# A change to a kernel

A Trainium2 kernel in Tile. Each change is traced through the code before it is run; then its result is given, and at the end why.

## The inputs

From the reference program:

~~~python
D_MODEL = 1024
BATCH = 1
SEQ = 512
DEPTH = 2
DA_HEADS = 4
DA_QK_DIM = 64
DA_V_DIM = 2 * DA_QK_DIM
DA_ROT_DIM = DA_QK_DIM // 4
ROPE_THETA = 500000.0
Q_BLOCK = 128
RET_HEADS = 4
RET_QK_DIM = 32
RET_V_DIM = 2 * RET_QK_DIM
RET_THETA = 10000.0
RET_CHUNK = 128
POOL_GROUPS = 4
POOL_DIM = 64
POOL_WINDOWS = (2, 4, 8, 16)
DA_WIDTH = DA_HEADS * DA_V_DIM
RET_WIDTH = RET_HEADS * RET_V_DIM
POOL_WIDTH = POOL_GROUPS * POOL_DIM
MIX_WIDTH = DA_WIDTH + RET_WIDTH + POOL_WIDTH
SPLIT_SIZES = (DA_HEADS * 2 * DA_QK_DIM, DA_HEADS * 2 * DA_QK_DIM, DA_WIDTH,
               RET_HEADS * RET_QK_DIM, RET_HEADS * RET_QK_DIM, RET_WIDTH, RET_WIDTH,
               POOL_WIDTH)
IN_WIDTH = 2560
D_FF = 2816
CONV_WIDTH = 3
EPS = 1e-6
N_META = 16
GRID_W = 64
GLA_HEADS = 4
GLA_DK = 64
GLA_DV = 128
GLA_KEY = GLA_HEADS * GLA_DK
GLA_VAL = GLA_HEADS * GLA_DV
GLA_RANK = 16
GLA_TAU = 16.0
CHUNK = 64
ATT_HEADS = 8
ATT_KV_HEADS = 2
HEAD_DIM = 64
ATT_Q = ATT_HEADS * HEAD_DIM
def setup_inputs(seed=0):
    out = dict(first_inputs(seed))
    for name, value in second_inputs(seed + 1).items():
        if name != "x":
            out[name + "_2"] = value
    return out
def setup_inputs(seed=0):
    import zlib
    import numpy as np
    out = dict(_drawn_inputs(seed))
    spreads = {}
    factors = {'meta_tokens_2': 3.312,
     'norm_gains_2': 4.562,
     'gla_b2_2': 5.688,
     'gla_gn_2': 8.0,
     'q_norm_2': 8.0,
     'k_norm_2': 8.0,
     'b_merge_2': 8.0,
     'final_norm_2': 2.731}
    for name, (base, spread) in spreads.items():
        noise = np.random.default_rng([zlib.crc32(name.encode()), seed]).standard_normal(out[name].shape)
        drawn = base * np.exp(spread * noise) if base else spread * noise
        out[name] = __import__('jax').numpy.asarray(drawn.astype(out[name].dtype))
    for name, factor in factors.items():
        out[name] = (out[name] * factor).astype(out[name].dtype)
    return out
~~~

## The kernel

This version passes the check below. Parts that the changes do not touch are left out, as marked.

~~~python
import math
from contextlib import ExitStack
import numpy as np
import concourse.bacc as bacc
import concourse.bass as bass
import concourse.tile as tile
from concourse import mybir
from concourse._compat import with_exitstack
from concourse.bass_utils import run_bass_kernel_spmd
F32 = mybir.dt.float32
F32R = mybir.dt.float32r
BF16 = mybir.dt.bfloat16
# ... lines 13 to 15 left out
AX = mybir.AxisListType
PSUM = bass.MemoryType.PSUM
D = 1024
NX = 512
NMETA = 16
T2 = NX + NMETA
NK = 8
DFF = 2816
NF = DFF // 128
L = 2
EPS = 1e-6
LAM_INIT = [0.8 - 0.6 * math.exp(-0.3 * l) for l in range(L)]
V1 = 213
V2 = 48
SW8 = [i + 8 if i < 8 else (i - 8 if i < 16 else i) for i in range(32)]
SW16 = [(i + 16) % 32 for i in range(32)]
NSLOT = 62
FA = (1.5, 0.8), (1.5, 0.8)
FQ = 4.0, 4.0
LAG = 2
PO = ()
PR = 0
NO = 2
NR = 5
FRL = 1.5
FRN = 2.0
VG = 3
RG = 9
FG = (2.5, 1.0)
# ... lines 45 to 50 stand in the diff
VQ = 1
UO = ((0, 1, 2, 3),) * 3 + ((3, 2, 1, 0),)
FD = (1.3, 1.3, 1.3, 1.3, 1.3, 1.3)
MID = 4
class Net:
    def __init__(self, ctx, tc, d):
        nc = self.nc = tc.nc
        self.tc = tc
        self.d = d
        self.n = 0
        self.xp = ctx.enter_context(tc.tile_pool(name="xp", bufs=1))
        self.cp = ctx.enter_context(tc.tile_pool(name="cp", bufs=1))
        self.sp = ctx.enter_context(tc.tile_pool(name="sp", bufs=NSLOT))
        self.mp = ctx.enter_context(tc.tile_pool(name="mp", bufs=24))
        self.qp = ctx.enter_context(tc.tile_pool(name="qp", bufs=8))
        self.wp = ctx.enter_context(tc.tile_pool(name="wp", bufs=4))
        self.pstack = ctx.enter_context(ExitStack())
        self.block = 0
        self.filler = iter(())
# ... lines 70 to 75 stand in the diff
        self.xt = [self.xp.tile([128, T2], F32, name=f"xt{k}") for k in range(NK)]
        nc.scalar.dma_start(self.v1[:, : 2 * V1], d["vec1"])
        nc.gpsimd.dma_start(self.cst, d["cst"])
        nc.scalar.dma_start(self.v2, d["vec2"])
        self.pre = []
        self.ident = self.cst[:, 0:128]
        self.c1024 = self.cst[:, 128:129]
        self.c128 = self.cst[:, 129:130]
        self.hm64 = self.cst[:, 130:132]
    def begin(self, srcs, T, g):
        nc = self.nc
        ws = [self.wtiles() for _ in srcs]
        c = slice(0, T)
        xs = []
        for k in range(0, NK, 2):
            for i, ((raw, _, _), s) in enumerate(zip(ws, srcs)):
                o = 128 * k % WU
                nc.sync.dma_start(raw[128 * k // WU][:, o : o + 256], s[:, 128 * k : 128 * k + 256])
                if i == 0:
                    nc.sync.dma_start(self.xt[k][:, :NX], self.d["x"][k])
            nc.sync.dma_start(self.xt[k + 1][:, :NX], self.d["x"][k + 1])
        for k in range(NK):
            nc.gpsimd.dma_start(self.xt[k][:, NX:T2], self.d["meta"][k])
        for k in range(0, NK, 2):
            u, c2 = 128 * k // WU, slice(128 * k % WU, 128 * k % WU + 256)
            for w in ws[:1]:
                self.wsplit(*(t[u] for t in w), c2)
            xs.append(self.xsplit(k, g(k), c))
            for w in ws[1:]:
                self.wsplit(*(t[u] for t in w), c2)
            xs.append(self.xsplit(k + 1, g(k + 1), c))
        self.pre = [w[1:] for w in ws]
        for k in range(NK):
            self.sumsq(k, self.xt[k][:, c], c)
        return xs
    def nm(self, s):
        self.n += 1
        return f"{s}_{self.n}"
    def slot(self, name, dt=F32):
# ... lines 115 to 130 left out
    def P(self, name):
        return self.psP.tile([128, 2, 512], F32, tag="P", name=self.nm(name))
    def S(self, name):
        return self.psS.tile([128, 512], F32, tag="S", name=self.nm(name))
# ... lines 135 to 138 left out
    @staticmethod
    def flat(p):
        return p.rearrange("p a b -> p (a b)")[:, 256 : 256 + T2]
    def fill(self, us):
        while us > 0:
            c = next(self.filler, None)
            if c is None:
                return
            us -= c
    def need(self, *keys):
        for k in keys:
            while k not in self.got:
                if next(self.filler, None) is None and k not in self.got:
                    raise KeyError(k)
        r = [self.got.pop(k) for k in keys]
        return r if len(r) > 1 else r[0]
    def drain(self):
        for _ in self.filler:
            pass
    def table(self, f, r):
        self.nc.scalar.activation(self.small("tab")[:1, :1], r[:1, :1], f, scale=0.0)
    def wload(self, src):
        if self.pre:
            return self.pre.pop(0)
        w = []
        for c in range(0, src.shape[-1], WU):
            n = min(WU, src.shape[-1] - c)
            raw, hi, lo = (self.wtile(t) for t in ("raw", "whi", "wlo"))
            self.nc.sync.dma_start(raw[:, :n], src[:, c : c + n])
            self.wsplit(raw, hi, lo, slice(0, n))
            w.append((hi, lo))
        return tuple(zip(*w))
    def wtiles(self):
        return tuple([self.wtile(t) for _ in range(1024 // WU)] for t in ("raw", "whi", "wlo"))
    def wtile(self, n):
        return self.wp.tile([128, WU], F32 if n in ("raw", "sum") else F32R, tag=n, name=self.nm(n), bufs=WB[n])
    @staticmethod
# ... lines 176 to 183 stand in the diff
        h = self.slot(name + "h", F32R)
        l = self.slot(name + "l", F32R)
        nc.scalar.activation(h[:, :T], a, AF.Copy)
        nc.vector.tensor_tensor(out=l[:, :T], in0=a, in1=h[:, :T], op=ALU.subtract)
        return h, l
    def mm(self, *a, **k):
# ... lines 190 to 195 stand in the diff
        whole = T == NX and len(halves) == 2
        for i, (a, b) in enumerate(((wh, xh), (wh, xl), (wl, xh))):
            st, sp = first and i == 0, last and i == 2
            lh = self.wcol(a, wc, M)
            if whole:
                self.mm(ps[:M, :], lhsT=lh, rhs=b[:, :NX], start=st, stop=sp)
                continue
            for h in halves:
                c = slice(0, 256) if h == 0 else slice(256, T)
                if T == NX:
                    o = ps[:M, c]
                else:
                    o = ps[:M, 0, 256:512] if h == 0 else ps[:M, 1, 0 : T - 256]
                self.mm(o, lhsT=lh, rhs=b[:, c], start=st, stop=sp)
    def outs(self, n, T, name="g", tag=None):
        if self.block == 1:
            ps = [(tag or self.A)(name) for _ in range(n)]
            return [(p, p) for p in ps]
        ps = [self.P(name) for _ in range(n)]
        return [(p[:, 0, :], p[:, 0, :]) if T == NX else (p, self.flat(p)) for p in ps]
    def group(self, srcs, xs, T, ps, halves=((0, 1),), r=None):
        ws = [self.wload(c) for c in srcs]
        rb = None
        for hv in halves:
            for k in range(NK):
                for w, o in zip(ws, ps):
                    self.mm3(o[0], w, k * 128, xs[k], T, k == 0, k == NK - 1, halves=hv)
                if r is not None and hv is halves[-1] and k == MID:
                    rb = self.stats2(r, T)
        return rb
    def job(self, key, srcs, xs, T, evac, M=128):
        us = (6 * 0.113 if T == T2 else 3 * 0.216)
        res = []
        for i, src in enumerate(srcs):
            w = self.wload(src)
            p = self.outs(1, T, tag=self.block == 1 and self.F)[0]
            for k in range(NK):
                self.mm3(p[0], w, k * M, xs[k], T, k == 0, k == NK - 1, M)
                yield us
            res.append(evac(i, p[1]))
        self.got[key] = res[0] if len(res) == 1 else res
    def xsplit(self, k, g, c=slice(0, NX), dst=None):
        if g is None:
            return None
        nc = self.nc
        x = self.xt[k][:, c]
        h, l = dst or (self.slot("xh", F32R), self.slot("xl", F32R))
        nc.scalar.activation(h[:, c], x, AF.Copy, scale=g)
        nc.vector.scalar_tensor_tensor(out=l[:, c], in0=x, scalar=g, in1=h[:, c], op0=ALU.mult, op1=ALU.subtract)
        return h, l
    def sumsq(self, k, src, c):
        nc = self.nc
        if k == 0:
            if c.start == 0:
                self.acc = self.slot("acc")
            nc.scalar.activation(self.acc[:, c], src, AF.Square)
        else:
            sq = self.slot("sq")
            nc.scalar.activation(sq[:, c], src, AF.Square)
            nc.vector.tensor_tensor(out=self.acc[:, c], in0=self.acc[:, c], in1=sq[:, c], op=ALU.add)
    def finish(self, k, T, g):
        c = slice(0, T)
        r = self.xsplit(k, g(k), c)
        self.sumsq(k, self.xt[k][:, c], c)
        if self.forms is not None and NK // 2 <= k < NK - 1:
            self.form(k - NK // 2, T, g)
        return r
    def form(self, k, T, g):
        nc = self.nc
        a, b = slice(0, T // 2), slice(T // 2, T)
        x1, x2 = self.xt[k], self.xt[k + NK // 2]
        g1, g2 = g(k), g(k + NK // 2)
        t, u, v = self.slot("tt"), self.slot("tu"), self.slot("tv")
        stt = lambda o, i, s, j: nc.vector.scalar_tensor_tensor(
            out=o, in0=i, scalar=s, in1=j, op0=ALU.mult, op1=ALU.subtract
        )
        nc.scalar.activation(t[:, a], x1[:, a], AF.Copy, scale=g1)
        stt(u[:, a], x1[:, b], g1, t[:, a])
        stt(v[:, a], x2[:, b], g2, u[:, a])
        nc.vector.tensor_tensor(out=u[:, b], in0=v[:, a], in1=t[:, a], op=ALU.subtract)
        stt(v[:, b], x2[:, a], g2, v[:, a])
        self.forms.append((self.split(u[:, :T], "fu"), self.split(v[:, :T], "fv")))
    def compact(self, sq, blocks, col, ps, off=0, stride=1):
# ... lines 279 to 284 left out
    def rsqrt(self, ps, blocks, w, f=None, scale=None):
# ... lines 286 to 288 left out
        m0 = 4 * w
        t = self.small("rs_t")
        if meta:
            nc.gpsimd.memset(t[:, m0:n], 1.0)
        parts = [(128, blocks[0], min(blocks[-1] + 1, 4))] + ([(NMETA, 4, 5)] if meta else [])
        for p, b0, b1 in parts:
            o, i = t[:p, w * b0 : w * b1], ps[:p, w * b0 : w * b1]
            if f is not None:
# ... lines 297 to 300 left out
            if scale is None:
                nc.vector.tensor_scalar(out=o, in0=i, scalar1=EPS, scalar2=None, op0=ALU.add)
            else:
                nc.vector.tensor_scalar(out=o, in0=i, scalar1=scale, scalar2=EPS, op0=ALU.mult, op1=ALU.add)
# ... lines 305 to 309 left out
        nc.vector.tensor_scalar(
            out=y.bitcast(I32), in0=a.bitcast(I32), scalar1=-1, scalar2=0x5F3759DF, op0=ALU.mult, op1=ALU.add
# ... lines 312 to 314 left out
        nc.vector.scalar_tensor_tensor(out=b, in0=a, scalar=-10.0 / 3, in1=a, op0=ALU.add, op1=ALU.mult)
        nc.vector.scalar_tensor_tensor(out=y, in0=b, scalar=5.0, in1=y, op0=ALU.add, op1=ALU.mult)
        nc.vector.scalar_tensor_tensor(out=a, in0=y, scalar=-0.5 * 0.375**3, in1=y, op0=ALU.mult, op1=ALU.mult)
        nc.vector.tensor_tensor(out=a, in0=a, in1=t, op=ALU.mult)
        nc.vector.scalar_tensor_tensor(out=y, in0=a, scalar=1.5 * 0.375, in1=y, op0=ALU.add, op1=ALU.mult)
# ... lines 320 to 333 left out
    def bc_ps(self, T):
        return self.S("bc") if T == NX else self.flat(self.P("bc"))
    def stats(self, T):
        ps = self.S("ssq")
# ... lines 338 to 340 left out
    def stats2(self, r, T):
        rb = self.slot("rbc")
        for bl in (range(4),) if T == NX else (range(4), (4,)):
            bc = self.S("bc")
# ... lines 345 to 347 left out
            self.nc.scalar.copy(rb[:, t0 : t0 + n], bc[:, :n])
        return rb
    def mul_r(self, ps, rb, name):
        T = ps.shape[-1]
        t = self.slot(name)
        self.nc.vector.tensor_tensor(out=t[:, :T], in0=ps, in1=rb[:, :T], op=ALU.mult)
        return t
    def rope(self, t, C, Sn, mask, T, name, pool=None):
# ... lines 356 to 359 left out
        (pool or nc.vector).tensor_tensor(out=o[:, :T], in0=t[:, :T], in1=C[:, :T], op=ALU.mult)
        nc.vector.tensor_tensor(out=s[:, :T], in0=s[:, :T], in1=Sn[:, :T], op=ALU.mult)
        nc.vector.tensor_tensor(out=o[:, :T], in0=o[:, :T], in1=s[:, :T], op=ALU.add)
        return o
    def load(self, name, src, n):
        t = self.slot(name)
        self.nc.gpsimd.dma_start(t[: src.shape[0], :n], src)
# ... lines 367 to 369 left out
    def evac_y(self, m, ps, c, gcol, y=None):
# ... lines 371 to 373 left out
        nc.scalar.activation(y[:, c], ps, AF.Copy, scale=gcol(m))
        return y
    def out1(self, srcs, ks, ins, ys, gcol, next_g, tn):
        nc = self.nc
        m0 = NK - len(srcs)
        ws = [[self.wload(s) for s in src] for src in srcs]
        ps = [[self.A("oh") for _ in srcs] for _ in range(2)]
        H = (slice(0, 256), slice(256, NX))
        rb = self.slot("rbp")
        for hf in range(2):
            c = H[hf]
            bl = (2 * hf, 2 * hf + 1)
            for i in range(len(srcs)):
                for n, (wi, col, k) in enumerate(ks):
                    self.mm3(
                        ps[hf][i], ws[i][wi], col, ins[k], NX, n == 0, n == len(ks) - 1, halves=(hf,)
# ... lines 390 to 392 left out
                self.evac_y(m0 + i, ps[hf][i][:, c], c, gcol, ys[m0 + i])
            pss = self.S("ssy")
            self.compact(self.acc, bl, self.c1024, pss)
            r = self.rsqrt(pss, bl, 1)
            bc = self.S("bcy")
            self.bcast(r, bl, bc)
            nc.scalar.copy(rb[:, c], bc[:, c])
        for hf in range(2):
            c = H[hf]
            cn = slice(256, tn) if hf else c
            if hf == 0:
                xs = []
            for k in range(NK):
                nc.vector.tensor_tensor(out=ys[k][:, c], in0=ys[k][:, c], in1=rb[:, c], op=ALU.mult)
                nc.vector.tensor_tensor(out=self.xt[k][:, c], in0=self.xt[k][:, c], in1=ys[k][:, c], op=ALU.add)
                if hf == 0:
                    xs.append((self.slot("xh", F32R), self.slot("xl", F32R)))
                self.xsplit(k, next_g(k), cn, xs[k])
# ... lines 411 to 413 left out
    def mixer1(self, l, xs):
        nc, d = self.nc, self.d
        wi = d["w_in"]
        T = NX
# ... lines 418 to 430 left out
        ps = self.outs(3, T)
        r = self.stats(NX)
        hv = ((0, 1),) if l == 0 else ((0,), (1,))
        rb = self.group([wi[l, 0], wi[l, 1], wi[l, 4]], xs, T, ps[:3], halves=hv, r=r)
# ... lines 435 to 524 left out
        def pool_half(i, p):
# ... lines 526 to 528 left out
            cur, sh, lo = u, 1, 0
            sums = []
            for _ in range(2 * i + 2):
                lo = lo + sh
# ... lines 533 to 536 left out
                cur, sh = s, sh * 2
# ... lines 538 to 565 left out
        pend = []
# ... lines 567 to 654 left out
        def s1(h, i):
# ... lines 656 to 660 left out
            qb = slice(n - 128, n)
            st = self.small("dst")
            scs = []
            for m in range(2):
                a = slice(64 * m, 64 * m + 64)
# ... lines 666 to 670 left out
                nc.vector.reduce_max(out=st[:, m : m + 1], in_=sc[:, :n], axis=AX.X)
            return st, scs
        def sB(h, i, st, scs):
# ... lines 674 to 677 left out
            p = [self.slot("dp") for _ in range(2)]
            for m in range(2):
                nc.scalar.activation(
                    p[m][:, :n], scs[m][:, :n], AF.Exp, scale=r8[:, i : i + 1], bias=st[:, 2 + m : 3 + m],
# ... lines 682 to 687 left out
            nc.vector.scalar_tensor_tensor(
                out=p[0][:, :n], in0=p[1][:, :n], scalar=st[:, 8:9], in1=p[0][:, :n], op0=ALU.mult, op1=ALU.add
# ... lines 690 to 692 left out
        def s2(h, i, p):
            n = 128 * (i + 1)
            tr = self.S("dtr")
# ... lines 696 to 698 left out
        def sD(h, i, tr):
            n = 128 * (i + 1)
            at = self.slot("dat")
            nc.scalar.copy(at[:, :n], tr[:, :n])
            return at
        od = {}
        def s3(h, i, at):
            if i == UO[h][0]:
                od[h] = self.S("od"), self.small("dss")
            o, ss = od[h]
            c = slice(128 * i, 128 * i + 128)
            for j in range(i + 1):
                nc.tensor.matmul(
                    o[:, c], lhsT=at[:, 128 * j : 128 * j + 128], rhs=vda[j][:, 128 * h : 128 * h + 128],
                    start=j == 0, stop=j == i,
                )
        def s4(h, i):
# ... lines 716 to 721 left out
            for _ in range(2):
                nc.vector.tensor_tensor(out=ss[:, 0:4], in0=ss[:, 0:4], in1=r1, op=ALU.mult)
            rv = self.rsqrt(ss, B4, 1, scale=1.0 / 128)
# ... lines 725 to 731 left out
        def fin2(os):
            tr = self.S("dto")
            for b in B4:
                c = slice(128 * b, 128 * b + 128)
# ... lines 736 to 738 left out
            nc.scalar.activation(h[:, V], tr, AF.Copy, scale=g)
            nc.vector.scalar_tensor_tensor(
                out=l[:, V], in0=tr, scalar=g, in1=h[:, V], op0=ALU.mult, op1=ALU.subtract
# ... lines 742 to 745 left out
        def wo_group(ms, tag):
            p = self.outs(len(ms), T, "wo", tag)
            w = [self.wload(d["w_out"][l, m]) for m in ms]
            wouts[ms] = (p, w)
            for n, k in enumerate(worder[:7]):
                while len(o_da) <= k if k < 4 else k not in mixl:
                    yield 1e9
                src = o_da[k] if k < 4 else mixl[k]
                for j in range(len(ms)):
                    self.mm3(p[j][0], w[j], 128 * k, src, T, n == 0, False)
                    yield 0.65
        def tail_jobs(t):
            yield from t
            yield from wo_group((0, 1), self.F)
# ... lines 760 to 765 left out
        def step(op, n):
            if not 0 <= n < N:
                return
            if op == "A":
                st_[n] = s1(*un[n])
            elif op == "B":
                st_[n] = sB(*un[n], *st_[n])
            elif op == "C":
                st_[n] = s2(*un[n], st_[n])
            elif op == "D":
                st_[n] = sD(*un[n], st_[n])
            elif op == "E":
                s3(*un[n], st_.pop(n))
            elif op == "F":
                f = s4(*un[n])
                if f:
                    q4.append((n, f))
            elif q4 and n >= q4[0][0]:
                fin2(q4.pop(0)[1])
        for n in range(N + 5):
            if n == RG:
                ret_gate()
            for o in ORD.split():
# ... lines 789 to 792 left out
        while q4:
            fin2(q4.pop(0)[1])
        self.fill(1e8)
        for _ in wo_group((2, 3), self.A):
            pass
        ys = []
        gcol = self.c1(l, 8)
        for ms in ((0, 1), (2, 3)):
            p, w = wouts[ms]
            for j, m in enumerate(ms):
                self.mm3(p[j][0], w[j], 128 * 3, o_da[3], T, False, True)
                ys.append(self.evac_y(m, p[j][1], V, gcol))
        mix = o_da + o_ret + o_pool
        p = self.outs(2, T, "wo")
        for j, m in enumerate((4, 5)):
            w = self.wload(d["w_out"][l, m])
            for n, k in enumerate(worder):
                self.mm3(p[j][0], w, 128 * k, mix[k], T, n == 0, n == NK - 1)
# ... lines 811 to 814 left out
    def mlp1(self, l, xs, next_g, tn):
        nc, d = self.nc, self.d
        V = slice(0, NX)
# ... lines 818 to 820 left out
        acts, pend = [], []
        def conv(m):
            cs = []
            for c, u in zip((m, m + NF), pend[m]):
                o = self.slot("cc")
                nc.scalar.activation(o[:, V], u[:, 16:T2], AF.Identity, scale=w2(c), bias=cb(c))
                for s, w in ((15, w1), (14, w0)):
                    nc.vector.scalar_tensor_tensor(
                        out=o[:, V], in0=u[:, s : s + NX], scalar=w(c), in1=o[:, V], op0=ALU.mult, op1=ALU.add
# ... lines 830 to 833 left out
            acts.append(self.split(cs[1][:, V], "ca"))
        self.psum(1)
        for m in range(NF):
            if m == 0:
                p4 = self.outs(4, NX, "up")
                p2 = self.outs(2, NX, "up", self.F)
                r = self.stats(NX)
                src = [up[l, i // 2 + NF * (i % 2)] for i in range(6)]
                self.group(src[:4], xs, NX, p4, halves=((0,), (1,)))
                self.group(src[4:5], xs, NX, p2[:1])
                rb = self.group(src[5:], xs, NX, p2[1:], r=r)
            if m < 3:
                ps = (p4 + p2)[2 * m : 2 * m + 2]
            else:
                ps = self.outs(2, NX, "up")
                for i in range(2):
                    self.group([up[l, m + NF * i]], xs, NX, ps[i : i + 1])
            us = []
            for p in ps:
                u = self.slot("cu")
                nc.gpsimd.memset(u[:, 14:16], 0.0)
                nc.vector.tensor_tensor(out=u[:, 16:T2], in0=p[1], in1=rb[:, V], op=ALU.mult)
                us.append(u)
            pend.append(us)
            if m >= 2:
                conv(m - 2)
        conv(NF - 2)
        conv(NF - 1)
        ys = []
        gcol = self.c1(l, 24)
        srcs = lambda m: d["w_down"][l, m]
        for m in range(NK - 1):
            p = self.outs(1, NX, "dn")[0]
            self.down(srcs(m), acts, NX, p)
            ys.append(self.evac_y(m, p[1], V, gcol))
        return self.out1(
            [[srcs(NK - 1)]], [(0, 128 * k, k) for k in range(NF)], acts, ys, gcol, next_g, tn
        )
    def down(self, src, acts, T, p):
        n = len(acts)
        for k in range(n):
            if 128 * k % WU == 0:
                w = self.wload(src[:, 128 * k : min(128 * k + WU, 128 * n)])
# ... lines 877 to 910 stand in the diff
            for i, (a, b) in enumerate(((0, 0), (0, 1), (1, 0))):
                self.mm(
# ... lines 913 to 957 stand in the diff
            r = self.stats(T)
            for n in (3,) + (1,) * (NR - 3):
                ps = self.outs(n, T, "gu")
                o = len(done)
                last = o + n == NR
                hv = ((0,), (1,)) if n > 1 else ((0, 1),)
                rb = self.group(srcs[o : o + n], xs, T, ps, halves=hv, r=r if last else None)
                for p in ps:
                    if last:
                        done.append(p[1])
                        continue
# ... lines 969 to 1044 stand in the diff
        ps = [self.outs(1, NX, "dn")[0][0] for _ in range(2)]
        m = NK - 1
        for hf in range(2):
            c = slice(256 * hf, 256 * hf + 256)
            bl = (2 * hf, 2 * hf + 1)
            n = len(acts)
            for k in range(n):
                self.mm3(ps[hf], ws, 128 * k, acts[k], NX, k == 0, k == n - 1, halves=(hf,))
            xv = self.xt[m][:, c]
            nc.vector.scalar_tensor_tensor(out=xv, in0=ps[hf][:, c], scalar=0.5, in1=xv, op0=ALU.mult, op1=ALU.add)
            self.sumsq(m, xv, c)
            pss = self.S("ssq")
            self.compact(self.acc, bl, self.c1024, pss)
            bc = self.S("bc")
            self.bcast(self.rsqrt(pss, bl, 1), bl, bc)
            self.finals(out, bc, c)
    def finals(self, out, rb, c):
        nc = self.nc
        for k in range(NK):
            y = self.slot("fy")
            nc.vector.scalar_tensor_tensor(
                out=y[:, c], in0=self.xt[k][:, c], scalar=self.v2[:, 2 * V2 + k : 2 * V2 + k + 1],
                in1=rb[:, c], op0=ALU.mult, op1=ALU.mult,
            )
            (nc.sync if k % 2 else nc.scalar).dma_start(out[k][:, c], y[:, c])
    def mixer2(self, l, xs, next_g):
        nc, d = self.nc, self.d
        last = l == L - 1
        T = T2
        TO = NX if last else T2
        B5 = range(5)
        BO = range(4 if last else 5)
        self.psum(2)
        w2 = d["w_in2"]
        PERM = lambda b: (128, b * 128) if b < 4 else (NMETA, NX)
        ropc = self.load("ropc", d["rope_ax"][0], T)
        rops = self.load("rops", d["rope_ax"][1], T)
        ps = self.outs(2, T)
        r = self.stats(T)
        rb = self.group([w2[l, 0], w2[l, 1]], xs, T, ps, r=r)
# ... lines 1085 to 1094 left out
        def to_tok(t, blocks):
            p = self.P("tt")
# ... lines 1097 to 1101 left out
        va = [self.slot("va") for _ in range(4)]
        vam = self.slot("vam")
        def evac_t(name):
            return lambda i, p: self.mul_r(p, rb, name)
        def evac_raw(i, p):
            t = self.slot("qx")
            nc.scalar.copy(t, p)
            return t
        def evac_lr(i, p):
            lr = self.slot("lr")
            nc.vector.tensor_tensor(out=lr[:32], in0=p[:32], in1=rb[:32], op=ALU.mult)
            nc.gpsimd.memset(lr[32:33, :], 1.0)
            return lr
        def put_v(h, t):
            p = to_tok(t, B5)
            for b in range(4):
                nc.scalar.copy(va[b][:, 128 * h : 128 * h + 128], p[:, 0, 128 * b : 128 * b + 128])
            nc.scalar.copy(vam[:NMETA, 128 * h : 128 * h + 128], p[:NMETA, 1, :128])
        def gate(i, m):
            g = self.need(("g", i, m))
            nc.scalar.activation(g[:, :TO], g[:, :TO], AF.Sigmoid, bias=self.c2(l, 32 + 8 * i)(m))
            return g
        def jobs():
            for j in range(1, 4):
                yield from self.job(("q", j), [w2[l, 2 + j]], xs, T, evac_raw)
            yield from self.job("lr", [d["w_lr"][l]], xs, T, evac_lr, M=32)
            for i in range(2):
                yield from self.job(("qa", i), [w2[l, 6 + i]], xs, T, evac_t("qa"))
                yield from self.job(("ka", i), [w2[l, 8 + i]], xs, T, evac_t("ka"))
            pend = None
            for h in range(4):
                yield from self.job("tva", [w2[l, 10 + h]], xs, T, evac_t("tva"))
                if pend:
                    put_v(*pend)
                    yield 0.6
                pend = (h, self.got.pop("tva"))
            yield from self.job(("r", 0), [w2[l, 14]], xs, TO, evac_t("ra"))
            put_v(*pend)
            self.got["v"] = True
            for h in range(1, 4):
                yield from self.job(("r", h), [w2[l, 14 + h]], xs, TO, evac_t("ra"))
            for i in (1, 0):
                for m in range(NK):
                    yield from self.job(("g", i, m), [w2[l, 18 + 8 * i + m]], xs, TO, evac_t("gg"))
            for m in range(NK):
                p = self.outs(1, TO, "pb")[0]
                w = self.wload(d["w_pab"][l, m][:, 512:])
                for k in range(4):
                    self.mm3(p[0], w, 128 * k, o_b[k], TO, k == 0, k == 3)
                    yield 0.68
# ... lines 1152 to 1155 left out
        def qk_norm(t, name):
            sq = self.slot("qsq")
            nc.scalar.activation(sq, t, AF.Square)
            vs = self.S("qva")
# ... lines 1160 to 1167 left out
        def q_ready(j, t):
# ... lines 1169 to 1173 left out
            if not last:
                bc = self.S("bcm")
# ... lines 1176 to 1178 left out
        tv = self.mul_r(ps[1][1], rb, "tv")
        k_raw = self.slot("kraw")
        nc.scalar.copy(k_raw, ps[0][1])
# ... lines 1182 to 1192 left out
        mq32 = None if last else self.sq128("mq32")
        qx = {0: q_ready(0, self.need(("q", 0)))}
        p = to_tok(tv, B5)
        vb, vbm = self.slot("vb"), self.sq128("vbm")
        nc.scalar.copy(vb[:, :NX], p[:, 0, :])
        nc.scalar.copy(vbm[:NMETA, :], p[:NMETA, 1, :128])
        self.fill(FQ[l])
        kst = []
        for hf in range(2):
            a, o = slice(64 * hf, 64 * hf + 64), slice(64 - 64 * hf, 128 - 64 * hf)
            kh, kl = self.slot("kh", F32R), self.slot("kl", F32R)
            nc.scalar.activation(kh[a], kx[a], AF.Copy)
            nc.vector.tensor_tensor(out=kl[a], in0=kx[a], in1=kh[a], op=ALU.subtract)
            nc.scalar.activation(kh[o], kx[a], AF.Copy)
            nc.scalar.activation(kl[o], kl[a], AF.Copy)
# ... lines 1208 to 1210 left out
        def q_stack(q):
            res = []
            for hf in range(2):
                a, o = slice(64 * hf, 64 * hf + 64), slice(64 - 64 * hf, 128 - 64 * hf)
                s = self.slot("qst", F32R)
                nc.scalar.activation(s[a], q[a], AF.Copy)
                nc.vector.tensor_tensor(out=s[o], in0=q[a], in1=s[a], op=ALU.subtract)
                res.append(s)
            return res
        def s1(sc, terms):
            for jj, kc in ((0, slice(0, 256)), (1, slice(256, T2))):
                o = sc[:, 0, 256:512] if jj == 0 else sc[:, 1, 0 : T2 - 256]
                ops = [(q, kk) for q, hf in terms for kk in kst[hf]]
                for i, (q, kk) in enumerate(ops):
                    nc.tensor.matmul(o, lhsT=q, rhs=kk[:, kc], start=i == 0, stop=i == len(ops) - 1)
        def softmax(sc, scale, nscale):
            st = self.small("st")
            f = self.flat(sc)
            nc.vector.reduce_max(out=st[:, 0:1], in_=f, axis=AX.X)
            nc.vector.tensor_scalar(out=st[:, 1:2], in0=st[:, 0:1], scalar1=nscale, scalar2=None, op0=ALU.mult)
            p = self.slot("pp")
            nc.scalar.activation(p, f, AF.Exp, scale=scale, bias=st[:, 1:2], accum_out=st[:, 2:3])
# ... lines 1233 to 1235 left out
        def s2(sc, p):
            tr = self.S("ptr")
# ... lines 1238 to 1242 left out
            nc.scalar.copy(pt[:, :NX], tr)
            nc.scalar.copy(ptm[:NMETA, :], trm)
            return pt, ptm
        def s3(o, ptp, n=128):
            for b in range(5):
                for hf in range(2):
                    a = slice(64 * hf, 64 * hf + 64)
                    pt, ptm = ptp[hf]
                    c = slice(0, 128) if n == 128 else a
# ... lines 1252 to 1255 left out
        def evac_o(j, o):
            h, lo = self.slot("obh", F32R), self.slot("obl", F32R)
            nc.scalar.activation(h[:, :NX], o, AF.Copy)
            nc.vector.tensor_tensor(out=lo[:, :NX], in0=o, in1=h[:, :NX], op=ALU.subtract)
            o_b.append((h, lo))
# ... lines 1261 to 1266 left out
        for n in range(N + 4):
# ... lines 1268 to 1295 left out
            if 0 <= m < N:
# ... lines 1297 to 1301 left out
                elif u[2] == 1:
                    j, i, _ = u
# ... lines 1304 to 1309 left out
        if not last:
            for j in range(4):
                h, lo = o_b[j]
# ... lines 1313 to 1320 left out
        gt, ab = [], []
# ... lines 1322 to 1331 left out
        for b in B5:
            n, _ = PERM(b)
            nc.scalar.activation(ab[b][:n, :512], ab[b][:n, :512], AF.Exp, scale=-1.0)
        for b in B5:
            n, _ = PERM(b)
# ... lines 1337 to 1346 left out
        qd, kd, sm = {}, {}, {}
# ... lines 1348 to 1481 left out
        def g5(h, s, sm_):
# ... lines 1483 to 1487 left out
            parts = [(p, 0, NX)]
# ... lines 1489 to 1517 left out
        new = []
        for m in range(NK):
# ... lines 1520 to 1527 left out
            xv = self.xt[m][:, :TO]
# ... lines 1529 to 1535 left out
def tile_model(ctx: ExitStack, tc: tile.TileContext, d, out, stages=ALL):
# ... lines 1537 to 1545 left out
    first = stages[0]
# ... lines 1547 to 1553 left out
    xs = net.begin(w0[first[0]](*first[1:]), T0, g_of[first[0]](*first[1:]))
    for i, s in enumerate(stages):
# ... lines 1556 to 1564 left out
        net.next_forms = [] if nx[0] == "f2" else None
# ... lines 1566 to 1573 left out
        else:
            end = nx[0] == "end"
# ... lines 1576 to 1586 left out
def constants():
# ... lines 1588 to 1600 left out
    def table(rot, width, theta, reps):
# ... lines 1602 to 1605 left out
        C = np.ones((width, NX), f)
        S = np.zeros((width, NX), f)
# ... lines 1608 to 1629 left out
    C = np.ones((64, T2), f)
    S = np.zeros((64, T2), f)
# ... lines 1632 to 1736 left out
~~~

## The check

Each version is built for the chip and then run in the instruction-level simulator with its race detector on. The run must end, and the outputs must be finite and agree with the reference within bounds. A version can fail by a data race, a semaphore race, a deadlock, NaN or inf, wrong values, a read of memory that it has not written, or a refusal by the build. The simulator fills memory that was never written with NaN and refuses most reads of bytes that still belong to an earlier tile. Tile gives a tile its slot at its first write; tiles of one tag take their slots in the order in which the code first writes them, while other ready work may be reordered; a deadlock over slots is found when the kernel is built.

## Change 1, to the kernel above

~~~diff
--- before.py
+++ after.py
@@ -45,6 +45,8 @@
 FR = 0.0
 WU = 512
 WB = {"raw": 6, "sum": 3, "whi": 9, "wlo": 9}
+LEAD = 6
+USES = {"p1": ("a",), "p2": ("b",), "p6": ("s2",), "p5": ("s1",), "p7": ("s3",), "p4": ("d",), "p3": ("s4",), "g": "ab", "u": "cd"}
 ROUNDS = (8, 16, NF)
 DIRECT = (0, 3, 7, 11, 15, 18, 21)
 ORD = "f A0 B0 C1 D1 f E2 F2 G3"
@@ -70,6 +72,7 @@
         self.got = {}
         self.forms = None
         self.pinned = False
+        self.last = {}
         self.cst = self.cp.tile([128, 144], F32, name="cst")
         self.v2 = self.cp.tile([128, 2 * V2 + 8], F32, name="v2")
         self.v1 = self.slot("v1")
@@ -176,8 +179,9 @@
     def wcol(w, c, n):
         return w[c // WU][:, c % WU : c % WU + n]
     def wsplit(self, raw, hi, lo, c):
-        self.nc.scalar.activation(hi[:, c], raw[:, c], AF.Copy)
-        self.nc.vector.tensor_tensor(out=lo[:, c], in0=raw[:, c], in1=hi[:, c], op=ALU.subtract)
+        h = self.nc.scalar.activation(hi[:, c], raw[:, c], AF.Copy)
+        l = self.nc.vector.tensor_tensor(out=lo[:, c], in0=raw[:, c], in1=hi[:, c], op=ALU.subtract)
+        return h, l
     def split(self, a, name):
         nc = self.nc
         T = a.shape[-1]
@@ -190,6 +194,13 @@
         i = self.nc.tensor.matmul(*a, **k)
         if self.pinned:
             self.tc.keep_in_program_order(i)
+    def queue(self, key, i):
+        if key in self.last:
+            self.tc.add_manual_dep(
+                i.ins, self.last[key], mybir.DependencyInfo(mybir.DependencyClass.NoSync, mybir.DependencyReason.DATA),
+                reason="queue",
+            )
+        self.last[key] = i.ins.name
     def mm3(self, ps, w, wc, xs, T, first, last, M=128, halves=(0, 1)):
         wh, wl = w
         xh, xl = xs
@@ -877,34 +888,30 @@
             self.mm3(p[0], w, 128 * k % WU, acts[k], T, k == 0, k == n - 1)
     def c2(self, l, off):
         return lambda k: self.v2[:, l * V2 + off + k : l * V2 + off + k + 1]
-    def pair(self, gsrc, usrc):
+    def parts_of(self, gsrc, usrc):
         nc = self.nc
-        C = slice(0, WU)
-        raw = []
-        for src in (gsrc, usrc):
-            for h in range(2):
-                raw.append(self.wtile("raw"))
-                nc.sync.dma_start(raw[-1], src[:, WU * h : WU * h + WU])
-        a, b, c, d = raw
-        def parts(t):
+        t = {}
+        def get(n):
+            if n in t:
+                return t[n]
+            if n in "abcd":
+                h = slice(WU * (n in "bd"), WU * (n in "bd") + WU)
+                t[n] = self.wtile("raw")
+                self.queue("raw", nc.sync.dma_start(t[n], (gsrc if n in "ab" else usrc)[:, h]))
+            else:
+                i, j = {"s1": "cd", "s2": ("s1", "a"), "s3": "ac", "s4": ("b", "s2")}[n]
+                i, j = get(i), get(j)
+                t[n] = self.wtile("sum")
+                op = ALU.add if n == "s1" else ALU.subtract
+                self.queue("sum", nc.vector.tensor_tensor(out=t[n], in0=i, in1=j, op=op))
+            return t[n]
+        def parts(n):
             h, l = self.wtile("whi"), self.wtile("wlo")
-            self.wsplit(t, h, l, C)
+            ih, il = self.wsplit(get(n), h, l, slice(0, WU))
+            self.queue("whi", ih)
+            self.queue("wlo", il)
             return h, l
-        def sum_(i, j, op=ALU.subtract):
-            t = self.wtile("sum")
-            nc.vector.tensor_tensor(out=t, in0=i, in1=j, op=op)
-            return t
-        w = {"a": parts(a), "b": parts(b)}
-        s1 = sum_(c, d, ALU.add)
-        s2 = sum_(s1, a)
-        w["s2"] = parts(s2)
-        s3 = sum_(a, c)
-        w["s1"] = parts(s1)
-        s4 = sum_(b, s2)
-        w["s3"] = parts(s3)
-        w["d"] = parts(d)
-        w["s4"] = parts(s4)
-        return w
+        return parts
     def prod(self, o, w, xs, c, first):
         for k in range(NK // 2):
             l = slice(128 * k, 128 * k + 128)
@@ -913,45 +920,98 @@
                     o, lhsT=w[a][:, l], rhs=xs[k][b][:, c], start=first and k == 0 and i == 0,
                     stop=k == NK // 2 - 1 and i == 2, skip_group_check=not first,
                 )
-    def strassen(self, w, xs, T, rb, act):
+    def whole(self, i, xs, T, rb, act):
+        ps = {}
+        def one(o):
+            def go(w):
+                p = self.outs(1, T, "gu")[0]
+                w = tuple(zip(*w))
+                for k in range(NK):
+                    self.mm3(p[0], w, k * 128, xs[k], T, k == 0, k == NK - 1)
+                ps[o] = self.mul_r(p[1], rb, "f" + o)
+                if o == "u":
+                    act(i, ps["g"], ps["u"], False)
+            return go
+        return {"g": one("g"), "u": one("u")}
+    def strassen(self, i, xs, T, rb, act):
         nc = self.nc
         h = T // 2
         a, b = slice(0, h), slice(h, T)
         x1, x2 = xs[: NK // 2], xs[NK // 2 :]
         f1, f2 = zip(*self.forms)
-        pa = self.P("yx")
-        Y, X = pa[:, 0, :h], pa[:, 1, :h]
         s, u = self.slot("fg"), self.slot("fu")
         tt = lambda o, i, j, op: nc.vector.tensor_tensor(out=o, in0=i, in1=j, op=op)
-        self.prod(Y, w["a"], x1, a, True)
-        nc.scalar.copy(s[:, a], Y)
-        self.prod(X, w["b"], x2, a, True)
-        tt(s[:, a], X, s[:, a], ALU.add)
-        yield
-        self.prod(Y, w["s2"], f2, a, False)
-        nc.scalar.copy(s[:, b], Y)
-        yield
-        pz = self.P("z")
-        Z = pz[:, 0, :h]
-        self.prod(Z, w["s1"], f1, a, True)
-        self.prod(Y, w["s3"], f1, b, False)
-        nc.scalar.copy(u[:, b], Y)
-        tt(u[:, b], Z, u[:, b], ALU.add)
-        yield
-        self.prod(Y, w["d"], f2, b, False)
-        tt(u[:, b], u[:, b], rb[:, b], ALU.mult)
-        tt(u[:, a], Y, rb[:, a], ALU.mult)
-        yield
-        self.prod(Z, w["s4"], x2, b, False)
-        tt(s[:, b], Z, s[:, b], ALU.add)
-        act(s, u, True)
-        yield
+        ps = {}
+        def p1(w):
+            Y = ps["Y"] = self.P("y")[:, 0, :h]
+            self.prod(Y, w[0], x1, a, True)
+            nc.scalar.copy(s[:, a], Y)
+        def p2(w):
+            X = self.S("x")[:, :h]
+            self.prod(X, w[0], x2, a, True)
+            tt(s[:, a], X, s[:, a], ALU.add)
+        def p6(w):
+            self.prod(ps["Y"], w[0], f2, a, False)
+            nc.scalar.copy(s[:, b], ps["Y"])
+        def p5(w):
+            Z = ps["Z"] = self.P("z")[:, 0, :h]
+            self.prod(Z, w[0], f1, a, True)
+        def p7(w):
+            self.prod(ps["Y"], w[0], f1, b, False)
+            nc.scalar.copy(u[:, b], ps["Y"])
+            tt(u[:, b], ps["Z"], u[:, b], ALU.add)
+        def p4(w):
+            self.prod(ps["Y"], w[0], f2, b, False)
+            tt(u[:, b], u[:, b], rb[:, b], ALU.mult)
+            tt(u[:, a], ps["Y"], rb[:, a], ALU.mult)
+        def p3(w):
+            self.prod(ps["Z"], w[0], x2, b, False)
+            tt(s[:, b], ps["Z"], s[:, b], ALU.add)
+            act(i, s, u, True)
+        return {"p1": p1, "p2": p2, "p6": p6, "p5": p5, "p7": p7, "p4": p4, "p3": p3}
+    @staticmethod
+    def product_order(kinds):
+        LAT = 24
+        need = {"p6": ("p1",), "p5": ("p1",), "p7": ("p6", "p5"), "p4": ("p7",), "p3": ("p7",), "p2": (), "p1": ()}
+        takes, frees = {"p1", "p5", "g", "u"}, {"p4", "p3", "g", "u"}
+        left = [(m, o) for m, kd in enumerate(kinds) for o in (("p1", "p2", "p6", "p5", "p7", "p4", "p3") if kd == "7" else ("g", "u"))]
+        end, out, t = {}, [], 0
+        hold = []
+        while left:
+            first = left[0][0]
+            best = None
+            for m, o in left:
+                if m > first + 1:
+                    break
+                at = max([t] + [end[m, d] + (0 if (d, o) in (("p1", "p5"), ("p5", "p7")) else LAT) for d in need.get(o, ()) if (m, d) in end])
+                if any((m, d) not in end for d in need.get(o, ())):
+                    continue
+                if o in takes:
+                    busy = [f for f in hold if f is None or f > t]
+                    if len(busy) >= 3:
+                        if None in busy and sum(f is None for f in busy) >= 3:
+                            continue
+                        at = max(at, sorted(f for f in busy if f is not None)[len(busy) - 3])
+                if best is None or at < best[0]:
+                    best = (at, m, o)
+            at, m, o = best
+            t = at + (48 if o in ("g", "u") else 12)
+            end[m, o] = t
+            left.remove((m, o))
+            if o in takes:
+                hold = [f for f in hold if f is None or f > at]
+                hold.append(t + LAT if o in ("g", "u") else None)
+            elif o in frees:
+                hold.remove(None)
+                hold.append(t + LAT)
+            out.append((m, o))
+        return out
     def ffn2(self, l, f, xs, g, next_g, out=None):
         nc, d = self.nc, self.d
         T = NX if (l, f) == (L - 1, 1) else T2
         self.psum(2)
         gw, uw, dw = d["ffn_g"][l, f], d["ffn_u"][l, f], d["ffn_d"][l, f]
-        acts = []
+        acts = {}
         srcs = [w for m in range(NF) for w in (gw[m], uw[m])]
         done = []
         if (l, f) == (0, 0):
@@ -969,76 +1029,68 @@
                     t = self.slot("gur")
                     nc.scalar.copy(t[:, :T], p[1])
                     done.append(t[:, :T])
-        def act(s, u, scale):
+        def act(i, s, u, scale):
             if scale:
                 nc.vector.tensor_tensor(out=s[:, :T], in0=s[:, :T], in1=rb[:, :T], op=ALU.mult)
             nc.scalar.activation(s[:, :T], s[:, :T], AF.Silu)
             nc.vector.tensor_tensor(out=s[:, :T], in0=s[:, :T], in1=u[:, :T], op=ALU.mult)
-            acts.append(self.split(s[:, :T], "fa"))
-        pend = iter(())
+            acts[i] = self.split(s[:, :T], "fa")
         new = []
-        seven = lambda m: m < NF and not (m in DIRECT or done[2 * m : 2 * m + 2])
-        wp = {}
-        def ahead(m):
-            if m not in wp and seven(m):
-                wp[m] = self.pair(srcs[2 * m], srcs[2 * m + 1])
+        seven = lambda m: not (m in DIRECT or done[2 * m : 2 * m + 2])
         def forms():
             for k in range(len(self.forms), NK // 2):
                 self.form(k, T, g)
         if done:
             forms()
-        for m in range(NF):
-            ahead(m)
-            self.pinned = m > 0
-            if seven(m):
-                if seven(m + 1) and m + 1 not in ROUNDS:
-                    ahead(m + 1)
-                cur = self.strassen(wp.pop(m), xs, T, rb, act)
-                next(cur)
-                next(pend, None)
-                next(cur)
-                next(pend, None)
-                next(cur)
-                pend = cur
-            else:
+        m0 = 0
+        for m1 in ROUNDS:
+            ms = list(range(m0, m1))
+            for m in ms[: 1 if not m0 and not done else (NR + 1) // 2 if not m0 else 0]:
                 ps = done[2 * m : 2 * m + 2]
-                o = 2 * m + len(ps)
-                if m == 0 and not ps:
+                if not ps:
                     ps = self.outs(2, T, "gu")
                     r = self.stats(T)
                     rb = self.group(srcs[:2], xs, T, ps, r=r)
                     forms()
                     ps = [p[1] for p in ps]
-                for i in range(o, 2 * m + 2):
-                    if len(ps) == 2:
-                        break
+                elif len(ps) == 1:
                     p = self.outs(1, T, "gu")
-                    self.group([srcs[i]], xs, T, p)
-                    ps.append(p[0][1])
-                    for _ in pend:
-                        pass
-                act(self.mul_r(ps[0], rb, "fg"), self.mul_r(ps[1], rb, "fu"), False)
-            if m + 1 in ROUNDS:
-                for _ in pend:
-                    pass
-                o = m + 1 - len(acts)
-                fin = m == NF - 1
+                    self.group([srcs[2 * m + 1]], xs, T, p)
+                    ps = ps + [p[0][1]]
+                act(m, self.mul_r(ps[0], rb, "fg"), self.mul_r(ps[1], rb, "fu"), False)
+                ms = ms[1:]
+            self.pinned = True
+            get, w, do = {}, {}, {}
+            order = self.product_order(["7" if seven(m) else "2" for m in ms])
+            for n in range(len(order) + LEAD):
+                if n < len(order):
+                    i, o = order[n]
+                    if i not in get:
+                        get[i] = self.parts_of(srcs[2 * ms[i]], srcs[2 * ms[i] + 1])
+                    w[i, o] = [get[i](p) for p in USES[o]]
+                if n >= LEAD:
+                    i, o = order[n - LEAD]
+                    m = ms[i]
+                    if i not in do:
+                        f = self.strassen if seven(m) else self.whole
+                        do[i] = f(m - m0, xs, T, rb, act)
+                    do[i][o](w.pop((i, o)))
+            self.pinned = False
+            fin = m1 == NF
+            if fin:
+                self.forms = self.next_forms
+            dsrc = lambda i: dw[i][:, 128 * m0 : 128 * m1]
+            for i in range(NK - 1 if fin and out is not None else NK):
+                p = self.outs(1, T, "dn")[0]
+                self.down(dsrc(i), acts, T, p)
+                xv = self.xt[i][:, :T]
+                nc.vector.scalar_tensor_tensor(out=xv, in0=p[1], scalar=0.5, in1=xv, op0=ALU.mult, op1=ALU.add)
                 if fin:
-                    self.forms = self.next_forms
-                dsrc = lambda i: dw[i][:, 128 * o : 128 * m + 128]
-                for i in range(NK - 1 if fin and out is not None else NK):
-                    p = self.outs(1, T, "dn")[0]
-                    self.down(dsrc(i), acts, T, p)
-                    xv = self.xt[i][:, :T]
-                    nc.vector.scalar_tensor_tensor(
-                        out=xv, in0=p[1], scalar=0.5, in1=xv, op0=ALU.mult, op1=ALU.add
-                    )
-                    if fin:
-                        new.append(self.finish(i, T, next_g))
-                if fin and out is not None:
-                    self.ending(out, self.wload(dsrc(NK - 1)), acts)
-                acts.clear()
-        self.pinned = False
+                    new.append(self.finish(i, T, next_g))
+            if fin and out is not None:
+                self.ending(out, self.wload(dsrc(NK - 1)), acts)
+            acts.clear()
+            m0 = m1
         return new
     def ending(self, out, ws, acts):
         nc = self.nc
~~~

### Trace

1. The diff by hunk.
 - Constants: `LEAD = 6` and `USES`. `WB` stays at raw 6, sum 3, whi 9, wlo 9.
 - `self.last`: a dict of instruction names.
 - `wsplit` now returns its two instructions.
 - `queue`: a NoSync edge between consecutive writers of one tag.
 - `pair` becomes `parts_of`, which makes tiles of raw, sum, whi and wlo lazily.
 - `whole` and `strassen` become dicts of callables. PSUM: Y and Z are each `self.P`, X is now `self.S`.
 - `product_order`: a host-side list scheduler.
 - `ffn2`: `acts` becomes a dict, and the round loop loads weights 6 entries ahead of the products.

2. Operands of the new code. `prod` uses `w[a][:, l]` with `l` up to 512 columns, and `w[0]` is the (h, l) pair from `parts`, each [128, 512]. In `whole`, `tuple(zip(*w))` turns two pairs into ((h0, h1), (l0, l1)), which `wcol` indexes by `c // WU`. These fit. `acts[i]` uses `m - m0`, so keys run from 0 to m1 - m0 - 1, and `down` reads `acts[k]` for k below `len(acts)`. The prefix calls pass `m` with m0 = 0, which is consistent.

3. Algebra, briefly. With s1 = c+d, s2 = s1-a, s3 = a-c and s4 = b-s2, these are the same four sums as the removed `pair`. Y collects a·x1, then s2·f2, s3·f1 and d·f2; Z collects s1·f1 and s4·x2. The operands match the removed generator.

4. whi and wlo in flight. When entry n is loaded, entries n-6 to n are live: 7 entries. `g` and `u` take two parts each. DIRECT members are at least 3 apart and the order mixes only m and m+1, so a window holds at most one g and one u: 7 + 2 = 9 tiles. Nine slots cover that exactly.

5. Does the sum tag, with 3 slots, cover the new order? That needs `product_order` run by hand. Round 2 is m = 8..15, with 11 and 15 direct, so kinds start 7,7,7,2. Call the first two blocks 0 and 1.
 - t=0: p1(0) at 0. t=12, hold [None].
 - p2(0) at 12. t=24.
 - p6(0) would be at 12+24=36 and p5(0) at 24, so p5(0). t=36, hold two None.
 - p6(0) at 36, listed before p1(1) at 36. t=48.
 - p7(0) would be at 48+24=72 and p1(1) at 48, so p1(1). t=60, hold three None.
 - p2(1) at 60; p5(1) is skipped because three None are held. t=72.
 - p7(0) at 72, ahead of p6(1) at 84. t=84.
 - p4(0) and p3(0) would be at 108 and p6(1) at 84, so p6(1). t=96.
 - p5(1) is still skipped by `sum(f is None for f in busy) >= 3`, and p7(1) lacks p5(1). p4(0) at 108. t=120, hold [None, None, 144].
 - p3(0) at 120; p5(1) gets `at` = 144. So p3(0) is next.
 The order is p1 p2 p5 p6 of 0, p1 p2 of 1, p7(0), p6(1), p4(0), p3(0), and only later p5(1).

6. Raw tiles along that order. Block 0 writes a, b, c, d; block 1 writes a', b'. That is 6 of 6. p6(1) needs c' and d'. By then s3(0) = a - c has been requested at p7(0), so a and c can go, leaving b, d, a', b', c', d'. Raw fits, because p7(0) precedes p6(1).

7. Sum tiles along that order. p5(0) writes s1(0) and p6(0) writes s2(0). p7(0) writes s3(0). p6(1) calls `get("s2")`, which calls `get("s1")` first, so s1(1) and then s2(1) are written. p3(0) calls `get("s4")`, which writes s4(0) from b and s2(0). First writes are therefore s1(0), s2(0), s3(0), s1(1), s2(1), s4(0).
 - s1(1) takes the slot of s1(0), whose readers (the p5(0) split and s2(0)) come earlier.
 - s2(1) takes the slot of s3(0), freed after the p7(0) split.
 - s4(0) needs a slot while s2(0), s1(1) and s2(1) occupy all three.

8. Which of the three can be released before s4(0) is written?
 - s2(0) is an input of s4(0) itself, so no.
 - s2(1) is read by the p6(1) split and by s4(1), which is later in the sum order, so no.
 - s1(1) is read by s2(1) and by the p5(1) split.
 Can the p5(1) split run early? It writes a whi tile, and `self.queue("whi", ih)` chains it behind the whi writer of p3(0). That writer is `wsplit(get("s4"), ...)` and reads s4(0). The same-tag first-write order says the same without the manual edge.
 The cycle is: s4(0) waits for the slot of s1(1), which waits for the p5(1) split, which is behind the p3(0) split, which reads s4(0).

9. Does reordering of other ready work break it? No matmul, DMA or PSUM release is part of the cycle, and the code fixes every member's order. The removed `pair` did not interleave blocks in this way: it requested the split of s1 before creating s4 within one block, with no foreign sums between.

10. Remaining places. The PSUM bufs of P and S stand in left-out lines and are not judged. `self.pinned` is set per round and cleared before `down`; this only orders matmuls. The X tile in S is [128, 512] F32, one bank, with at most 264 columns used.

11. Weighing. The cycle in steps 7 and 8 arises in round 2 of every `ffn2` call and does not depend on timing, since `product_order` is a fixed host computation. It is met while slots are assigned during the build, before any value could be wrong. The forecast is a deadlock over the sum slots, found at build.

Verdict before the run: it deadlocks (chance of passing: 5 in 100).

### Result

The version deadlocked.

~~~text
DeadlockException: Deadlock detected!
Tile sum_2692_12397 (needed by I-12398, InstTensorTensor from kernel.py::906) is waiting for a slot of tag 'sum' of pool 'wp' (bufs=3); all of that tag's slots are held by sum_2661_12206, sum_2684_12358, sum_2685_12360.
Tile raw_2707_12476 (needed by I-12477, InstDMACopy from kernel.py::900) is waiting for a slot of tag 'raw' of pool 'wp' (bufs=6); all of that tag's slots are held by raw_2653_12190, raw_2664_12212, raw_2669_12269, raw_2682_12354, raw_2683_12356, raw_2695_12416.
If the tiles on a line above must be live at the same time, raise bufs= for their tag or give some of them another tag.
  line 1783, in kernel: with tile.TileContext(nc) as tc:
~~~

## Trying a fix

Steps 7 and 8 found this: sum_2692 is s4(0); sum_2661, sum_2684 and sum_2685 are s2(0), s1(1) and s2(1). The raw line follows from it. Overwriting s2 with s4 needs no fourth slot. Separately, p2(2) was ordered before p1(2), although it adds onto that result.

~~~diff
--- before.py
+++ after.py
@@ -902,5 +902,5 @@
                 i, j = {"s1": "cd", "s2": ("s1", "a"), "s3": "ac", "s4": ("b", "s2")}[n]
                 i, j = get(i), get(j)
-                t[n] = self.wtile("sum")
+                t[n] = j if n == "s4" else self.wtile("sum")
                 op = ALU.add if n == "s1" else ALU.subtract
                 self.queue("sum", nc.vector.tensor_tensor(out=t[n], in0=i, in1=j, op=op))
@@ -973,5 +973,5 @@
     def product_order(kinds):
         LAT = 24
-        need = {"p6": ("p1",), "p5": ("p1",), "p7": ("p6", "p5"), "p4": ("p7",), "p3": ("p7",), "p2": (), "p1": ()}
+        need = {"p6": ("p1",), "p5": ("p1",), "p7": ("p6", "p5"), "p4": ("p7",), "p3": ("p7",), "p2": ("p1",), "p1": ()}
         takes, frees = {"p1", "p5", "g", "u"}, {"p4", "p3", "g", "u"}
         left = [(m, o) for m, kd in enumerate(kinds) for o in (("p1", "p2", "p6", "p5", "p7", "p4", "p3") if kd == "7" else ("g", "u"))]
@@ -984,5 +984,5 @@
                 if m > first + 1:
                     break
-                at = max([t] + [end[m, d] + (0 if (d, o) in (("p1", "p5"), ("p5", "p7")) else LAT) for d in need.get(o, ()) if (m, d) in end])
+                at = max([t] + [end[m, d] + (0 if (d, o) in (("p1", "p2"), ("p1", "p5"), ("p5", "p7")) else LAT) for d in need.get(o, ()) if (m, d) in end])
                 if any((m, d) not in end for d in need.get(o, ())):
                     continue
~~~

With s4 written over s2 after the p6 split, every round's recounted order keeps at most three sum and six raw tiles, and nine whi and wlo tiles still suffice. The new p1 edge keeps p2 from reading unwritten s. No space is added. The risk left is in the PSUM and slot counts on left-out lines, which likely hold three P tiles. Chance of passing: 85 in 100.

The patched version passed the check.

The run confirms the patch as a whole; neither part was tried alone, and nothing was run on a chip. It cures the fault. Given up: `s4` shares the tile of `s2`, so it waits for the `p6` split's reads. "`sum_2692` is s4(0)" carries step 5's round 2 labels; the printed names fit round 1 of call (0, 0), m = 4 and 5. The forecast's three `P` tiles were a guess at left-out lines.

## Why change 1 failed

The rule: at each first write of a tag, the older tiles still to be read by that instruction, or by one that cannot run before it, must leave a slot free. Here the `p5` split of the next block reads its `s1` but cannot run before `s4`, because the `whi` tile it writes comes after that of the `p3` split, which reads `s4`. It comes from the stated slot rule, by which a tag's tiles are first written in code order. The removed `pair` made all sums of one block before the next block's, so no foreign sum stood between `s2` and `s4`.

A second fault stood behind the first. A product that adds onto an earlier product's result must be ordered after it, and here neither `need` nor the choice by time did so for `p2`. `"p2": ()` let `p2` start at once while `p1` waited for a held tile, so `tt(s[:, a], X, s[:, a], ALU.add)` would read `s` before its first write, and `p1` would then overwrite the sum. By the recount this meets the third seven-product block in a row. The removed generator fixed `p1` before `p2` in its code.

On a chip. The build stops while the instructions are being ordered, so no program exists and nothing reaches a chip.

The trace in hindsight. Steps 7 and 8 decided it, and they hold for the blocks they follow.

One location is incomplete. Step 11 says the cycle "arises in round 2 of every `ffn2` call" and leaves out round 1, which already meets it. In call (0, 0), kinds 2,7,7,7,2 give the same order for m = 4 and 5, with the blocks shifted.

Step 5 stops just before `p2` of the third block is chosen ahead of its `p1`, and step 3, which compares the algebra, does not ask about that order. The trace so missed the second fault. Step 6's count of six raw tiles holds. Step 10 leaves PSUM to left-out lines; the passing run of the patched version gives no sign of a fault there.

To carry over. When a host-side scheduler interleaves blocks whose tiles share a tag, list that tag's first writes in issue order and, at each one, count the new tile and every older tile that is still to be read by that write or by an instruction that cannot run before it. Do this from the first round on and compare the count with `bufs`. Check too that the order made by the scheduler puts each step after every step whose result it reads, whether the dependency table names that step directly or the order follows in another way.
